# A change to a kernel

A Trainium2 kernel in Tile. Each change is traced through the code before it is run; then its result is given, and at the end why.

## The inputs

From the reference program:

~~~python
D_MODEL = 1024
BATCH = 1
SEQ = 512
DEPTH = 2
N_RET_HEADS = 4
RET_HEAD_DIM = 128
RET_WIDTH = N_RET_HEADS * RET_HEAD_DIM
POOL_WINDOWS = (2, 4, 8, 16)
POOL_GROUP_DIM = 128
POOL_WIDTH = len(POOL_WINDOWS) * POOL_GROUP_DIM
MIX_WIDTH = RET_WIDTH + POOL_WIDTH
IN_WIDTH = 4 * RET_WIDTH + POOL_WIDTH
CHUNK = 128
ROPE_BASE = 10000.0
CONV_WIDTH = 31
D_FF = -(-8 * D_MODEL // (3 * 256)) * 256
EPS = 1e-6
N_EVEN = (DEPTH + 1) // 2
N_ODD = DEPTH // 2
kernel_name = "retention_pool_conformer_hybrid"
_drawn_inputs = setup_inputs
def setup_inputs(seed: int = 0) -> dict:
    key = jax.random.key(seed)
    ks = jax.random.split(key, 24)
    f32 = jnp.float32
    def dense(k, shape, fan_in):
        return jax.random.normal(k, shape, f32) * (fan_in ** -0.5)
    def gain(k, shape):
        return 1.0 + 0.05 * jax.random.normal(k, shape, f32)
    def bias(k, shape):
        return 0.01 * jax.random.normal(k, shape, f32)
    return {
        "x": jax.random.normal(ks[0], (BATCH, SEQ, D_MODEL), f32),
        "positions": jnp.broadcast_to(jnp.arange(SEQ, dtype=jnp.int32), (BATCH, SEQ)),
        "mixer_norm_g": gain(ks[1], (DEPTH, D_MODEL)),
        "ffn_norm_g": gain(ks[2], (DEPTH, D_MODEL)),
        "final_norm_g": gain(ks[3], (D_MODEL,)),
        "ret_w_in": dense(ks[4], (N_EVEN, D_MODEL, IN_WIDTH), D_MODEL),
        "ret_norm_g": gain(ks[5], (N_EVEN, RET_WIDTH)),
        "pool_w": dense(ks[6], (N_EVEN, len(POOL_WINDOWS), POOL_GROUP_DIM, POOL_GROUP_DIM), POOL_GROUP_DIM),
        "pool_scale": gain(ks[7], (N_EVEN, POOL_WIDTH)),
        "mix_w_out": dense(ks[8], (N_EVEN, MIX_WIDTH, D_MODEL), MIX_WIDTH),
        "conv_w_pw1": dense(ks[9], (N_ODD, D_MODEL, 2 * D_MODEL), D_MODEL),
        "conv_b_pw1": bias(ks[10], (N_ODD, 2 * D_MODEL)),
        "conv_w_dw": dense(ks[11], (N_ODD, CONV_WIDTH, D_MODEL), CONV_WIDTH),
        "conv_b_dw": bias(ks[12], (N_ODD, D_MODEL)),
        "conv_ln_g": gain(ks[13], (N_ODD, D_MODEL)),
        "conv_ln_b": bias(ks[14], (N_ODD, D_MODEL)),
        "conv_w_pw2": dense(ks[15], (N_ODD, D_MODEL, D_MODEL), D_MODEL),
        "conv_b_pw2": bias(ks[16], (N_ODD, D_MODEL)),
        "ffn_w_gate": dense(ks[17], (DEPTH, D_MODEL, D_FF), D_MODEL),
        "ffn_w_up": dense(ks[18], (DEPTH, D_MODEL, D_FF), D_MODEL),
        "ffn_w_down": dense(ks[19], (DEPTH, D_FF, D_MODEL), D_FF),
    }
def setup_inputs(seed=0):
    import zlib
    import numpy as np
    out = dict(_drawn_inputs(seed))
    spreads = {}
    factors = {'ret_norm_g': 2.747,
     'conv_b_pw1': 8.0,
     'conv_b_dw': 6.593,
     'conv_ln_b': 22.095,
     'conv_b_pw2': 8.0,
     'pool_scale': 2.719,
     'conv_ln_g': 3.551}
    for name, (base, spread) in spreads.items():
        noise = np.random.default_rng([zlib.crc32(name.encode()), seed]).standard_normal(out[name].shape)
        drawn = base * np.exp(spread * noise) if base else spread * noise
        out[name] = __import__('jax').numpy.asarray(drawn.astype(out[name].dtype))
    for name, factor in factors.items():
        out[name] = (out[name] * factor).astype(out[name].dtype)
    return out
~~~

## The kernel

This version passes the check below. Parts that the changes do not touch are left out, as marked.

~~~python
import itertools
from contextlib import ExitStack
import numpy as np
import concourse.bass as bass
import concourse.tile as tile
from concourse import mybir
from concourse._compat import with_exitstack
F32 = mybir.dt.float32
F32R = mybir.dt.float32r
I32 = mybir.dt.int32
AF = mybir.ActivationFunctionType
ALU = mybir.AluOpType
PSUM = bass.MemoryType.PSUM
P = 128
D = 1024
S = 512
KT = D // P
NT = S // P
H = 4
DFF = 2816
FT = DFF // P
FH = FT // 2
NSTD = 4
GROUPS = [range(h + i, h + j) for h in (0, FH) for i, j in ((0, 3), (3, 7), (7, 11))]
CW = 31
EPS = 1e-6
CHUNK = 2048
AHEAD = 1
WARM = 10
FULL = slice(0, S)
NDVE = 2
HALVES = (slice(0, S // 2), slice(S // 2, S))
_VEC = {}
# ... lines 34 to 38 left out
NVEC = _at
_CON = {}
# ... lines 41 to 44 left out
NCON = _at
TWO_PI = 6.283185307179586476925286766559
S1 = 2048.0
MAGIC = 12582912.0
# ... lines 49 to 68 left out
def trunk(ctx: ExitStack, tc: tile.TileContext, a: dict):
    nc = tc.nc
    const = ctx.enter_context(tc.tile_pool(name="const", bufs=1))
    sm = ctx.enter_context(tc.tile_pool(name="sm", bufs=2))
    res = ctx.enter_context(tc.tile_pool(name="res", bufs=1))
    wp = ctx.enter_context(tc.tile_pool(name="wp", bufs=AHEAD + 1))
    xp = ctx.enter_context(tc.tile_pool(name="xp", bufs=1))
    wk = ctx.enter_context(tc.tile_pool(name="wk", bufs=2))
    pmm = ctx.enter_context(tc.tile_pool(name="pmm", bufs=3, space=PSUM))
    paux = ctx.enter_context(tc.tile_pool(name="paux", bufs=2, space=PSUM))
    vec = const.tile([P, NVEC], F32, name="vec")
    con = const.tile([P, NCON], F32, name="con")
    vg = const.tile([P, KT], F32, name="vg")
    def V(name, i=0, n=1):
        o, _ = _VEC[name]
        return vec[:, o + i:o + i + n]
    def C(name, i=0, n=None):
        o, w = _CON[name]
        return con[:, o + i:o + i + (w if n is None else n)]
    warm = sm.tile([P, 1], F32, tag="warm", name="warm", bufs=1)
    nc.vector.memset(warm, 0.0)
    nc.scalar.activation(warm, warm, AF.Identity)
    nc.sync.dma_start(vg, a["vec"][:, :KT])
    ident = C("ident")
    ones = C("ones")
    zero = wk.tile([P, S], mybir.dt.bfloat16, tag="act", name="zero")
    nc.vector.memset(zero, 0.0)
    idle = paux.tile([P, S], F32, tag="aux", name="ps_idle")
# ... lines 97 to 102 left out
    for layer in range(2):
        if layer:
            plan += [("w_pw1", i, 8, 256) for i in range(8)]
            plan += [("w_pw2", i, 4, 512) for i in range(2)] + [("w_pw2", i, 8, 256) for i in (2, 3)]
        plan += [(f"w_gu{layer}", i, 8, 256) for i in range(NSTD)]
    ready = {}
    state = {"started": 0, "next": 0, "used": 0}
    raws = {}
    halved = {("w_pw1", 6), ("w_pw1", 7), ("w_pw2", 0), ("w_pw2", 1)}
    def start_load():
        i = state["started"]
        if i >= len(plan):
            return
        state["started"] += 1
        name, j, kt, c = plan[i]
        raw = wp.tile([P, CHUNK], F32, tag="wr", name=f"wr{i}", bufs=AHEAD + 1)
        if i == 0:
            for k in range(KT):
                s = slice(k * c, (k + 1) * c)
                nc.sync.dma_start(X[:, k, :], xT[k])
                nc.sync.dma_start(raw[:, s], a[name][j][:, s])
            nc.sync.dma_start(con, a["con"])
        elif (name, c) == ("w_pw2", 512):
            for q in range(2):
                nc.sync.dma_start(raw.rearrange("p (k c) -> p k c", c=c)[:, :, 256 * q:256 * (q + 1)],
                                  a[name][q].rearrange("p (k c) -> p k c", c=256)[:, kt * j:kt * (j + 1), :])
        else:
            pieces = 4 if i == 1 else 1
            step = kt * c // pieces
            for k in range(pieces):
                s = slice(k * step, (k + 1) * step)
                nc.sync.dma_start(raw[:, s], a[name][j][:, s])
        raws[i] = raw
    BESIDE = (48, 16)
    def split_tiles(i, beside=False):
        t = wp.tile([P, P + 2 * CHUNK], F32R, tag=f"w{i % 2}", name=f"w{i}", bufs=1)
        at = [P + n * CHUNK - (BESIDE[n] if beside else 0) for n in range(2)]
        return [t[:, x:x + CHUNK] for x in at]
    def split_load(pieces=1, apart=False):
        i = state["next"]
        if i >= len(plan):
            return
        if i not in raws:
            start_load()
        state["next"] += 1
        name, j, kt, c = plan[i]
        n = kt * c
        raw = raws.pop(i)
        wh, wl = split_tiles(i, (name, j) in halved)
        ready[(name, j)] = (wh[:, :n].rearrange("p (k c) -> p k c", c=c),
                            wl[:, :n].rearrange("p (k c) -> p k c", c=c))
        pieces = KT if i == 0 else 4 if i == 1 else pieces
        step = n // pieces
        for k in range(pieces):
# ... lines 157 to 163 left out
            yield
    def chunk(name, j, ahead=AHEAD):
        i = state["used"]
        assert plan[i][:2] == (name, j), (plan[i], name, j)
        state["used"] += 1
        while state["next"] <= min(i + ahead, len(plan) - 1):
            for _ in split_load():
                pass
        return ready.pop((name, j))
    def mm3(out, wh, wl, xh, xl, start, stop):
        nc.tensor.matmul(out, lhsT=wh, rhs=xh, start=start, stop=False)
        nc.tensor.matmul(out, lhsT=wh, rhs=xl, start=False, stop=False)
        nc.tensor.matmul(out, lhsT=wl, rhs=xh, start=False, stop=stop)
    def feature_major(ps, wh, wl, xh, xl, cols=FULL, between={}, ks=range(KT)):
        for k in ks:
            if k in between:
                between[k]()
            for i in range(2):
                c = slice(i * P, (i + 1) * P)
                mm3(ps[:, i, cols], wh[:, k, c], wl[:, k, c], xh[k][:, cols], xl[k][:, cols], k == 0, k == KT - 1)
    def high_first(ps, wh, wl, xh, xl, cols, ks, k0=0):
        for low in range(2):
            for k in ks:
                for i in range(2):
                    c = slice(i * P, (i + 1) * P)
                    o = ps[:, i, cols]
                    if low:
                        nc.tensor.matmul(o, lhsT=wh[:, k - k0, c], rhs=xl[k][:, cols], start=False, stop=k == KT - 1)
                    else:
                        nc.tensor.matmul(o, lhsT=wh[:, k - k0, c], rhs=xh[k][:, cols], start=k == 0, stop=False)
                        nc.tensor.matmul(o, lhsT=wl[:, k - k0, c], rhs=xh[k][:, cols], start=False, stop=False)
    def split_scaled(h, l, src, scale):
        nc.scalar.activation(h, src, AF.Identity, scale=scale)
        nc.vector.scalar_tensor_tensor(l, src, scale, h.bitcast(F32), ALU.mult, ALU.subtract)
    def split(h, l, src):
        nc.scalar.copy(h, src)
        nc.vector.tensor_tensor(l, src, h.bitcast(F32), ALU.subtract)
    X = res.tile([P, KT, S], F32, name="X")
    xT = a["xT"].rearrange("(k p) s -> k p s", p=P)
    xin = None
    xgh = [None] * KT
    xgl = [None] * KT
    def norm_input(k, gain, acc, pool=None):
        pool = pool or xp
        xgh[k] = pool.tile([P, S], F32R, tag=f"xgh{k}", name=f"xgh{k}")
        xgl[k] = pool.tile([P, S], F32R, tag=f"xgl{k}", name=f"xgl{k}")
        split_scaled(xgh[k], xgl[k], X[:, k, :], gain)
        if acc is not None:
            square(k, acc)
    def square(k, acc):
        if k == 0:
            nc.scalar.activation(acc, X[:, 0, :], AF.Square)
        else:
            sq = wk.tile([P, S], F32, tag="sq", name=f"sq{k}")
            nc.scalar.activation(sq, X[:, k, :], AF.Square)
            nc.vector.tensor_tensor(acc, acc, sq, ALU.add)
    def rsqrt(hv, n, tag, pool=None):
        pool = pool or sm
        y = pool.tile([P, n], F32, tag=f"rs_y{tag}", name="rs_y")
        t = pool.tile([P, n], F32, tag=f"rs_t{tag}", name="rs_t")
        half = pool.tile([P, n], I32, tag=f"rs_i{tag}", name="rs_i")
        nc.vector.tensor_single_scalar(half, hv.bitcast(I32), 1, ALU.logical_shift_right)
        nc.vector.tensor_scalar(y.bitcast(I32), half, -1.0, float(0x5F3759DF - (1 << 22) - (1 << 31)), ALU.mult, ALU.add)
        for _ in range(3):
            nc.vector.tensor_tensor(t, y, y, ALU.mult)
            nc.vector.tensor_tensor(t, t, hv, ALU.mult)
            nc.vector.scalar_tensor_tensor(y, t, 1.5, y, ALU.subtract, ALU.mult)
        return y
    def token_sums(acc, cols=FULL):
        ps = paux.tile([P, S], F32, tag="aux", name="ps_ms")
        n = (cols.stop - cols.start) // P
        for t in range(n):
            at = cols.start + t * P
            nc.tensor.matmul(ps[:, t:t + 1], lhsT=acc[:, at:at + P], rhs=ones, start=True, stop=True)
        return ps[:, :n]
    def spread(v, name, out=None):
        n = v.shape[1]
        ps = paux.tile([P, S], F32, tag="aux", name=f"ps_{name}")
        for t in range(n):
            nc.tensor.matmul(ps[:, t * P:(t + 1) * P], lhsT=v[:, t:t + 1].to_broadcast([P, P]),
                             rhs=ident, start=True, stop=True)
        if out is None:
            out = wk.tile([P, n * P], F32, tag=f"bc_{name}", name=f"bc_{name}", bufs=1)
        nc.scalar.copy(out, ps[:, :n * P])
        return out
    def inv_rms(acc):
        v = sm.tile([P, NT], F32, tag="ms", name="ms")
        nc.vector.tensor_scalar(v, token_sums(acc), 0.5 / D, 0.5 * EPS, ALU.mult, ALU.add)
        return rsqrt(v, NT, "a4")
    def new_acc():
        return wk.tile([P, S], F32, tag="acc", name="acc", bufs=1)
    def pair(name):
        return pmm.tile([P, 2, S], F32, tag="mm", name=name)
    def add_residual(j, ps, gain=None, acc=None, bias=None, sign=ALU.add):
# ... lines 258 to 271 left out
    def both(ap):
        return ap.unsqueeze(1).to_broadcast([P, 2, S])
    def mixer():
        nonlocal xin
        with ExitStack() as m:
            mx = m.enter_context(tc.tile_pool(name="mx", bufs=1, reuse_waits="tile"))
# ... lines 278 to 280 left out
            HP, HS = P // 2, S // 2
            posi = mx.tile([P, HS], I32, tag="u", name="posi")
# ... lines 283 to 285 left out
            qk = [xp.tile([P, S], F32, tag=f"xgh{i}", name=f"qk{i}") for i in range(8)]
# ... lines 287 to 296 left out
            ang = mx.tile([P, HS], F32, tag="win", name="ang", bufs=2)
            kq = mx.tile([P, HS], F32, tag="win", name="kq", bufs=2)
            cosr = mx.tile([P, S], F32, name="cosr")
            sinr = mx.tile([P, S], F32, name="sinr")
# ... lines 301 to 318 left out
            for j in range(4):
# ... lines 320 to 322 left out
                for i in range(2):
                    q = qk[2 * j + i]
                    b = wk.tile([P, S], F32, tag="act", name="rot")
# ... lines 326 to 330 left out
            dec = mx.tile([P, H, S], F32, name="dec")
            nc.sync.dma_start(dec, a["dec"].rearrange("h p s -> p h s"))
            pw = wk.tile([P, 4, P], F32, tag="gu", name="pw")
            pwh = mx.tile([P, 4, P], F32R, name="pwh")
            pwl = mx.tile([P, 4, P], F32R, name="pwl")
# ... lines 336 to 339 left out
            for g in range(4):
                mh[4 + g] = mx.tile([P, S], F32R, name=f"mh{4 + g}")
                ml[4 + g] = mx.tile([P, S], F32R, name=f"ml{4 + g}")
            def pool_group(gi, ps):
                w = (2, 4, 8, 16)[gi]
                u = mx.tile([P, P + S], F32, tag="u", name="u")[:, :16 + S]
# ... lines 346 to 348 left out
                while d < w:
                    nxt = mx.tile([P, P + S], F32, tag="win", name="win", bufs=2)[:, :16 + S]
# ... lines 351 to 353 left out
                y = wk.tile([P, S], F32, tag="act", name="y")
# ... lines 355 to 357 left out
                yh = mx.tile([P, S], F32R, tag="yh", name="yh")
                yl = mx.tile([P, S], F32R, tag="yl", name="yl")
                split(yh, yl, y)
                po = paux.tile([P, S], F32, tag="aux", name=f"ps_p{gi}")
# ... lines 362 to 386 left out
            v = [xp.tile([P, S], F32, tag=f"xgl{t}", name=f"v{t}") for t in range(NT)]
            token_major("v", lambda t, ps: nc.vector.tensor_scalar_mul(v[t], ps, rtok[:, t:t + 1]))
            pos_ = [pair(f"ps_o{i}") for i in range(2)]
            for h in range(H):
                sT = []
                for j in range(NT):
                    n = S - j * P
                    ps = paux.tile([P, S], F32, tag="aux", name=f"ps_s{h}{j}")
                    nc.tensor.matmul(ps[:, :n], lhsT=qk[4 + h][:, j * P:(j + 1) * P], rhs=qk[h][:, j * P:],
                                     start=True, stop=True)
                    s = mx.tile([P, n], F32, tag=f"sT{j}", name=f"sT{h}{j}", bufs=2)
# ... lines 398 to 404 left out
            ret = [xp.tile([P, S], F32, tag=f"xgl{t}", name=f"ret{t}") for t in range(NT)]
            st = mx.tile([P, NT * H, 6], F32, name="st")
            ag = mx.tile([P, NT * H, 2], F32, name="ag")
# ... lines 408 to 416 left out
            var = mx.tile([P, NT * H], F32, name="var")
# ... lines 418 to 423 left out
            def gate(t, ps):
                sg = xp.tile([P, S], F32, tag=f"xgl{4 + t}", name=f"sg{t}")
                nc.scalar.activation(sg, ps, AF.Silu, scale=rtok[:, t:t + 1])
                nc.vector.tensor_tensor(ret[t], ret[t], sg, ALU.mult)
            token_major("g", gate)
            acc = new_acc()
            for j2 in range(2):
                ws = [chunk("w_o", 2 * j2 + jj) for jj in range(2)]
                pss = [pair(f"ps_wo{2 * j2 + jj}") for jj in range(2)]
                for ks in ((4, 5, 6, 7), (0, 1, 2, 3)):
                    for jj in range(2):
                        wh, wl = ws[jj]
                        for k in ks:
                            if mh[k] is None:
                                pt = paux.tile([P, S], F32, tag="aux", name=f"ps_t{k}")
                                for t in range(NT):
                                    nc.tensor.transpose(pt[:, t * P:(t + 1) * P], ret[t][:, k * P:(k + 1) * P], ident)
                                mh[k] = mx.tile([P, S], F32R, tag=f"xgh{k}", name=f"mh{k}")
                                ml[k] = mx.tile([P, S], F32R, tag=f"xgl{k}", name=f"ml{k}")
# ... lines 443 to 449 left out
    def ffn(layer, acc, gain):
        with tc.tile_pool(name=f"fx{layer}", bufs=1, reuse_waits="tile") as fx, \
                tc.tile_pool(name=f"fl{layer}", bufs=1, reuse_waits="tile") as fl, \
                tc.tile_pool(name=f"fh{layer}", bufs=1, reuse_waits="tile") as fh, \
                tc.tile_pool(name=f"fe{layer}", bufs=1, reuse_waits="tile") as fe, \
                tc.tile_pool(name=f"ff{layer}", bufs=1, reuse_waits="tile") as ff, \
                tc.manual_schedule(engines={mybir.EngineType.PE, mybir.EngineType.DVE, mybir.EngineType.Activation}):
            for pool, n in ((fe, P - BESIDE[0]), (ff, BESIDE[0] - BESIDE[1])):
                gap = pool.tile([P, n], F32, tag="gap", name=f"gap{layer}")
                nc.vector.memset(gap[:1, :1], 0.0)
            return ffn_in(layer, acc, gain, fx, fl, fh, fe, ff)
    def ffn_in(layer, acc, gain, fx, fl, fh, fe, ff):
        A, B = HALVES
        HS = S // 2
        Q = 4 * P
        row = {}
# ... lines 466 to 471 left out
        def load_gu(f):
            if NSTD <= f < FT:
                raw_g[f] = wp.tile([P, CHUNK], F32, tag="wr", name=f"wg{layer}_{f}", bufs=AHEAD + 1)
                nc.sync.dma_start(raw_g[f], a[f"w_gu{layer}"][f])
        def load_dn(s):
            if s >= len(steps):
                return
            n, j = steps[s]
            k = len(GROUPS[n]) * P
            half, at = GROUPS[n][0] // FH, GROUPS[n][0] % FH * P
            raw_d[s] = fx.tile([P, 2, 4 * P], F32, tag="dr", name=f"dr{layer}_{s}", bufs=2)
            for i in range(2):
                nc.sync.dma_start(raw_d[s][:, i, :k], a[f"w_dn{layer}"][8 * half + 2 * j + i][:, at:at + k])
        def block(t, half, r):
            return t.rearrange("p (h k r c) -> p h k r c", h=2, k=4, r=2)[:, half, :, r, :]
        def plain_parts(f):
            raw = raw_g[f].rearrange("p (k r c) -> p k r c", k=8, r=2)
            for at, k in ((slice(0, 8), slice(0, 2 * Q)), (slice(4, 8), slice(2 * Q, 3 * Q))):
                yield raw[:, at, 0 if k.start == 0 else 1, :], k
        def three(ap):
            return ap.rearrange("p (k c) -> p k c", c=P)
        def plain_hi(f):
            if f >= FT:
                return
            if f % 2 == NSTD % 2:
                t = [q.tile([P, 3 * Q], F32R, tag=g, name=f"{g}{layer}_{f}") for q, g in ((fe, "eh"), (ff, "el"))]
            else:
                t = [x[:, :3 * Q] for x in split_tiles(base + NSTD - 1, True)]
            plain[f] = t
            for raw, c in plain_parts(f):
                nc.scalar.copy(three(t[0][:, c]), raw)
        def plain_lo(f):
            if f < FT:
                h, l = plain[f]
                for raw, c in plain_parts(f):
                    nc.vector.tensor_tensor(three(l[:, c]), raw, three(h[:, c].bitcast(F32)), ALU.subtract)
        def add_up(f):
            if f < FT:
                a11, a21, a12, a22 = [block(raw_g[f], half, r) for half in range(2) for r in range(2)]
                for o, i in ((a22, a21), (a21, a11), (a11, a22), (a12, a11)):
                    nc.vector.tensor_tensor(o, o, i, ALU.add)
        SUMS = {1: (1, 1), 2: (0, 0), 3: (0, 1), 4: (1, 0)}
        def sums_hi(f, i):
            if f >= FT:
                return
            if f not in sums:
                sums[f] = split_tiles(base + NSTD, True)
            nc.scalar.copy(block(sums[f][0], *SUMS[i]), block(raw_g[f], *SUMS[i]))
        def sums_lo(f):
            if f < FT:
                h, l = sums[f]
                nc.vector.tensor_tensor(l, raw_g[f], h.bitcast(F32), ALU.subtract)
        def dn_tiles(s):
            if s in dn or s >= len(steps):
                return
            late = s >= FT - first and (s - FT + first) % 2 == 0
            if layer and s >= len(steps) - 2:
                dn[s] = split_tiles(base + s, True)
            elif late:
                dn[s] = [q.tile([P, 3 * Q], F32R, tag=g, name=f"{g}{layer}d{s}")[:, i:i + 2 * Q]
                         for q, g, i in zip((fe, ff), ("eh", "el"), BESIDE)]
            else:
                dn[s] = [fx.tile([P, 2 * Q], F32R, tag=g, name=f"{g}{layer}d{s}") for g in ("dh", "dl")]
        def dn_part(t, s):
            return t[:, :4 * 2 * P].rearrange("p (i c) -> p i c", i=2)[:, :, :len(GROUPS[steps[s][0]]) * P]
        def dn_hi(s, i):
            if s < len(steps):
                dn_tiles(s)
                nc.scalar.copy(dn_part(dn[s][0], s)[:, i, :], dn_part(raw_d[s].rearrange("p i c -> p (i c)"), s)[:, i, :])
        def dn_lo(s):
            if s < len(steps):
                h, l = [dn_part(x, s) for x in dn[s]]
                nc.vector.tensor_tensor(l, dn_part(raw_d[s].rearrange("p i c -> p (i c)"), s), h.bitcast(F32),
                                        ALU.subtract)
        def weights(s):
            for i in range(2):
                dn_hi(s, i)
            dn_lo(s)
            load_dn(s + 2)
        th, tl, t4 = [None] * 4, [None] * 4, []
        xg, xr = {}, {}
        def scaled(k):
            xg[k] = wk.tile([P, 4, HS], F32, tag="gu", name=f"xg{k}")
            for i in range(2):
                nc.scalar.activation(xg[k][:, 2 * i:2 * i + 2, :], X[:, k + 4 * i, :].rearrange("p (h t) -> p h t", h=2),
                                     AF.Identity, scale=V("ffn_g", 8 * layer + k + 4 * i))
        def combined(k):
            g, r = xg[k], fx.tile([P, 3, HS], F32, tag="xr", name=f"xr{k}")
# ... lines 560 to 563 left out
            if k % 2 == 0:
                t4.append(fx.tile([P, 2, HS], F32, tag="hl", name=f"t4_{k}", bufs=8))
            nc.vector.scalar_tensor_tensor(t4[k // 2][:, k % 2, :], r[:, 1, :], -1.0, b21, ALU.mult, ALU.subtract)
            th[k] = fh.tile([P, 3 * HS], F32R, tag=f"th{k}", name=f"th{layer}_{k}")
            tl[k] = fl.tile([P, 3 * HS], F32R, tag=f"tl{k}", name=f"tl{layer}_{k}")
            xr[k] = r.rearrange("p b t -> p (b t)")
            nc.scalar.copy(th[k], xr[k])
        def combined_lo(k):
            nc.vector.tensor_tensor(tl[k], xr[k], th[k].bitcast(F32), ALU.subtract)
        def last_operand():
            for k in range(4):
                split(xgh[k][:, B], xgl[k][:, B], t4[k // 2][:, k % 2, :])
        def product(out, w, xs, first):
            h, l = w
            for k in range(4):
                xh, xl = xs(k)
                for n, (u, v) in enumerate(((h, xh), (h, xl), (l, xh))):
                    nc.tensor.matmul(out, lhsT=u[:, k, :], rhs=v, start=first and k == 0 and n == 0,
                                     stop=k == 3 and n == 2, skip_group_check=True)
        def plain_of(f, i):
            return [three(x)[:, 4 * i:4 * i + 4, :] for x in plain[f]]
        def sum_of(f, i):
            return [block(x, *SUMS[i]) for x in sums[f]]
        def whole(k0, cols):
            return lambda k: (xgh[k0 + k][:, cols], xgl[k0 + k][:, cols])
        def part(i):
            s = slice(i * HS, (i + 1) * HS)
            return lambda k: (th[k][:, s], tl[k][:, s])
        def store_hidden(f, s, t, sign=None):
            if sign is None:
                nc.vector.tensor_tensor(s, s, t, ALU.mult)
            else:
                nc.vector.scalar_tensor_tensor(s, s, sign, t, ALU.mult, ALU.mult)
            hh[f] = fx.tile([P, S], F32R, tag="hh", name=f"hh{f}", bufs=8)
            hl[f] = fx.tile([P, S], F32R, tag="hl", name=f"hl{f}", bufs=8)
            nc.scalar.copy(hh[f], s)
            return lambda: nc.vector.tensor_tensor(hl[f], s, hh[f].bitcast(F32), ALU.subtract)
        def hidden(f, ps):
            t = wk.tile([P, 2, S], F32, tag="gu", name="gu")
            s = wk.tile([P, S], F32, tag="act", name="act")
            nc.vector.tensor_tensor(t, ps, both(row["rb"]), ALU.mult)
            nc.scalar.activation(s, t[:, 0, :], AF.Silu)
            yield
            rest = store_hidden(f, s, t[:, 1, :], -1.0)
            yield
            rest()
            yield
        def down(ps, s, i, ks, cols=FULL, out=None):
            n, j = steps[s]
            g = GROUPS[n]
            wh, wl = [dn_part(x, s)[:, i, :].rearrange("p (k c) -> p k c", c=P) for x in dn[s]]
            for k in ks:
                mm3(ps[:, i, cols] if out is None else out, wh[:, k, :], wl[:, k, :], hh[g[k]][:, cols],
                    hl[g[k]][:, cols], k == 0, k == len(g) - 1)
        def piece(s):
            ps = pair(f"ps_dn{s}")
            for i in range(2):
                down(ps, s, i, range(len(GROUPS[steps[s][0]])))
            return ps
        def add_piece(s, ps, *args):
            add_residual(steps[s][1], ps, *args, sign=ALU.subtract)
        def cycle(f, before):
            s = f - first
            x, y = [pair(f"ps_{n}{f}")[:, 0, :HS] for n in "xy"]
            z = paux.tile([P, S], F32, tag="aux", name=f"ps_z{f}")[:, :HS]
            sn = [wk.tile([P, 2, HS], F32, tag="sq", name=f"sn{i}") for i in range(2)]
            g = wk.tile([P, 2, S], F32, tag="gu", name="gu")
            sil = wk.tile([P, S], F32, tag="act", name="act")
# ... lines 632 to 670 left out
        ps = [pair("ps_gu0")]
# ... lines 672 to 729 left out
        before = lambda: add_piece(0, p0)
# ... lines 731 to 733 left out
        ps = piece(s0 - 1)
        before()
        weights(s0)
        before = lambda: add_piece(s0 - 1, ps)
# ... lines 738 to 753 left out
    def finish(s0, before, steps, acc, weights, piece, add_piece, down):
        A, B = HALVES
        HS = S // 2
        pts, stats = {}, {}
        def squared(k, cols):
            sq = wk.tile([P, cols.stop - cols.start], F32, tag="sq", name="sqf")
            nc.scalar.activation(sq, X[:, k, cols], AF.Square)
            return sq
        def add_squares(sq, cols):
            nc.vector.tensor_tensor(acc[:, cols], acc[:, cols], sq, ALU.add)
        def gains(ks, cols):
            for k in ks:
                nc.scalar.activation(X[:, k, cols], X[:, k, cols], AF.Identity, scale=V("fin_g", k))
        def half_piece(ps, s, i, cols):
            down(ps, s, i, range(4), cols, ps[:, i, :])
        def bank(ps):
            return ps.rearrange("p (i t) -> p i t", i=2)
        def tail_add(ps, s, cols, tiles=(0, 1)):
            j = 2 * steps[s][1]
            x = X[:, j + tiles[0]:j + tiles[-1] + 1, cols]
            nc.vector.tensor_tensor(x, x, ps[:, tiles[0]:tiles[-1] + 1, :], ALU.subtract)
        def turn(t, ks):
            if t not in pts:
                pts[t] = pair(f"ps_x{t}")
            for k in ks:
                nc.tensor.transpose(pts[t][:, k // 4, k % 4 * P:(k % 4 + 1) * P], X[:, k, t * P:(t + 1) * P], ident)
        def sums(cols, parts, first=True, last=True):
            if first:
                stats[cols.start] = paux.tile([P, S], F32, tag="aux", name="ps_fs")
            for t in range(2):
                for n, src in enumerate(parts):
                    nc.tensor.matmul(stats[cols.start][:, t:t + 1], lhsT=src[:, t * P:(t + 1) * P], rhs=ones,
                                     start=first and n == 0 and t == 0, stop=last and n == len(parts) - 1, skip_group_check=True)
        def row_rsqrt(cols):
            v = sm.tile([P, 2], F32, tag="ms2", name="ms")
            nc.vector.tensor_scalar(v, stats[cols.start][:, :2], 0.5 / D, 0.5 * EPS, ALU.mult, ALU.add)
            return rsqrt(v, 2, "a2")
        def scale_row(t, i, r, vector):
            o = wk.tile([P, S], F32, tag=("act", "gu")[vector], name="o")
            src, r = pts[t][:, i, :], r[:, t % 2:t % 2 + 1]
            if vector:
                nc.vector.tensor_scalar_mul(o, src, r)
            else:
                nc.scalar.mul(o, src, r)
            nc.sync.dma_start(a["out"][t * P:(t + 1) * P, i * S:(i + 1) * S], o)
        pss = [piece(s0)]
# ... lines 800 to 818 left out
        pc = bank(paux.tile([P, S], F32, tag="aux", name="ps_tc"))
# ... lines 820 to 822 left out
        sqa = [squared(k, A) for k in (6, 7)]
        pb = bank(pair("ps_tb")[:, 0, :])
        half_piece(pb, s0 + 2, 0, B)
        half_piece(pb, s0 + 2, 1, B)
        gains((2, 3), FULL)
        gains((4, 5, 6, 7), A)
        sums(A, [acc[:, A]] + sqa)
# ... lines 830 to 833 left out
        pd = [bank(paux.tile([P, S], F32, tag="aux", name=f"ps_td{i}")) for i in range(2)]
# ... lines 835 to 852 left out
        sums(B, [sq7], first=False)
# ... lines 854 to 861 left out
    def conv(acc):
        with ExitStack() as m:
            cx = m.enter_context(tc.tile_pool(name="cx", bufs=1, reuse_waits="tile"))
            cw = m.enter_context(tc.tile_pool(name="cw", bufs=2, reuse_waits="tile"))
            W = CW + S
            HS = S // 2
            d = cx.tile([P, KT, S], F32, name="d")
            zl = cx.tile([P, KT, S], F32R, name="zl")
            zh = cx.tile([P, KT, S], F32R, name="zh")
            dsum = new_acc()
            mus = cx.tile([P, S], F32, name="mus")
            lrs = cx.tile([P, S], F32, name="lrs")
            us, Rs, dgs = {}, {}, {}
            late = {4: zh, 5: zl}
            def gated(j, ps, cols, between=lambda: None):
                n = cols.stop - cols.start
                if j not in us:
                    us[j] = cw.tile([P, W], F32, tag="uv" if j < NDVE else "u", name=f"u{j}")
                    nc.vector.memset(us[j][:, :CW], 0.0)
                t = wk.tile([P, 2, n], F32, tag="gu", name="gu")
                s = wk.tile([P, n], F32, tag="act", name="act")
                nc.vector.tensor_tensor(t, ps[:, :, cols], rb[:, cols].unsqueeze(1).to_broadcast([P, 2, n]), ALU.mult)
                nc.scalar.activation(s, t[:, 1, :], AF.Sigmoid, bias=V("b_pw1", 8 + j))
                between()
                nc.vector.scalar_tensor_tensor(us[j][:, CW + cols.start:CW + cols.stop], t[:, 0, :], V("b_pw1", j), s,
                                               ALU.add, ALU.mult)
            def to_rows(j, cols):
                if j not in Rs:
                    Rs[j] = (cw.tile([P, 4, 28 + S], F32, tag="R", name=f"R{j}") if j not in late else
                             late[j].rearrange("p k t -> p (k t)")[:, :4 * (28 + S)].bitcast(F32)
                             .rearrange("p (i t) -> p i t", i=4))
                    dgs[j] = cw.tile([P, 4, 8, 32], F32, tag="dg", name=f"dg{j}")
                    nc.gpsimd.tensor_tensor(
                        dgs[j].rearrange("p i g c -> p (i g) c"),
                        V("dw", 32 * j, 32).unsqueeze(2).to_broadcast([P, 32, 32]),
                        C("mask32").unsqueeze(1).to_broadcast([P, 32, 32]), ALU.mult)
                lo, hi = cols.start + 28 if cols.start else 0, cols.stop + 28
                for q in range(4):
                    nc.sync.dma_start(Rs[j][32 * q:32 * q + 32, :, lo:hi],
                                      us[j][:, q + lo:q + hi])
            def conv_tile(j, cols, between={}):
                ps = paux.tile([P, S], F32, tag="aux", name=f"ps_c{j}")
                n = cols.stop - cols.start
                for g in range(8):
                    if g in between:
                        between[g]()
                    for i in range(4):
                        nc.tensor.matmul(ps[32 * i:32 * i + 32, :n], lhsT=dgs[j][:, i, g, :],
                                         rhs=Rs[j][:, i, 4 * g + cols.start:4 * g + cols.stop],
                                         start=g == 0, stop=g == 7, skip_group_check=True)
                return ps[:, :n]
            PV = (NDVE, NDVE + 1)
            s1 = dsum
            s2 = cx.tile([P, S], F32, name="s2")
            piv = mus
            def bias_tile(j, ps):
                nc.scalar.activation(d[:, j, :], ps, AF.Identity, bias=V("b_dw", j))
            def second_sums(j, cols, between=lambda: None):
                sq = s2 if j == PV[0] else wk.tile([P, cols.stop - cols.start], F32, tag="sq", name="sqc")
                nc.scalar.activation(sq, d[:, j, cols], AF.Square)
                between()
                if j != PV[0]:
                    nc.vector.tensor_tensor(s2[:, cols], s2[:, cols], sq, ALU.add)
            def pivot_tile(j, ps, cols):
                dj = d[:, j, cols]
                nc.vector.scalar_tensor_tensor(dj, ps, V("b_dw", j), piv[:, cols], ALU.add, ALU.subtract)
                nc.vector.tensor_tensor(s1[:, cols], s1[:, cols], dj, ALU.add)
                second_sums(j, cols)
            def two(ap):
                return ap.unsqueeze(1).to_broadcast([P, 2, HS])
            def stats(cols):
                p1, p2 = token_sums(s1, cols), token_sums(s2, cols)
                mean = sm.tile([P, 2], F32, tag="lm", name="mean", bufs=1)
                var = sm.tile([P, 2], F32, tag="lv", name="var", bufs=1)
                t = sm.tile([P, 2], F32, tag="lt", name="msq", bufs=1)
                nc.vector.tensor_scalar_mul(mean, p1, 1.0 / D)
                nc.vector.tensor_scalar(var, p2, 0.5 / D, 0.5 * EPS, ALU.mult, ALU.add)
                nc.vector.scalar_tensor_tensor(t, mean, 0.5, mean, ALU.mult, ALU.mult)
                nc.vector.tensor_tensor(var, var, t, ALU.subtract)
                return mean, rsqrt(var, 2, "a2")
            def centre(j, cols):
                dj = d[:, j:j + 2, cols]
                nc.vector.tensor_tensor(dj, dj, two(mus[:, cols]), ALU.subtract)
            def swish(j, cols):
                dj = d[:, j:j + 2, cols]
                nc.vector.tensor_tensor(dj, dj, two(lrs[:, cols]), ALU.mult)
                for i in (j, j + 1):
                    nc.scalar.activation(d[:, i, cols], d[:, i, cols], AF.Silu, scale=V("ln_g", i), bias=V("ln_b", i))
            def split_z(j, cols):
                dj = d[:, j:j + 2, cols]
                nc.scalar.copy(zh[:, j:j + 2, cols], dj)
                nc.vector.tensor_tensor(zl[:, j:j + 2, cols], dj, zh[:, j:j + 2, cols].bitcast(F32), ALU.subtract)
            row = {}
            def pivot_sum():
                nc.vector.tensor_tensor(dsum, d[:, PV[0], :], d[:, PV[1], :], ALU.add)
                row["sum"] = token_sums(dsum)
            def pivot_mean():
                row["piv"] = sm.tile([P, NT], F32, tag="lp", name="piv", bufs=1)
                nc.vector.tensor_scalar_mul(row["piv"], row["sum"], 1.0 / (2 * P))
            def into_sums(j, between=lambda: None):
                dj = d[:, j, :]
                nc.vector.tensor_tensor(dj, dj, piv, ALU.subtract)
                if j not in PV:
                    nc.vector.tensor_tensor(s1, s1, dj, ALU.add)
                second_sums(j, FULL, between)
            taps = iter([(j, q) for j in range(NDVE) for q in range(CW)])
            def some_taps(n):
                for j, q in itertools.islice(taps, n):
                    o, src = d[:, j, :], us[j][:, 1 + q:1 + q + S]
                    if q == 0:
                        nc.vector.tensor_scalar(o, src, V("dwc", CW * j), V("b_dw", j), ALU.mult, ALU.add)
                    else:
                        nc.vector.scalar_tensor_tensor(o, src, V("dwc", CW * j + q), o, ALU.mult, ALU.add)
            A, B = HALVES
            zhs = [zh[:, k, :] for k in range(KT)]
            zls = [zl[:, k, :] for k in range(KT)]
            def note(name, f, *args):
                row[name] = f(*args)
            def split_next(pieces=1):
                for _ in split_load(pieces):
                    pass
            def split_hi():
                load = split_load(1, True)
                next(load)
                return load
            def split_lo(load):
                for _ in load:
                    pass
                start_load()
            def one_tap():
                some_taps(1)
            def proj(j, between={}):
                pss[j] = pair(f"ps_pw{j}")
                feature_major(pss[j], *chunk("w_pw1", j, 0), xgh, xgl, between=between)
            def out_proj(w, j, cols):
                for i, q in enumerate((q0, q1)):
                    c = slice(2 * P * i, 2 * P * (i + 1))
                    high_first(q, w[0][:, :, c], w[1][:, :, c], zhs, zls, cols, range(j, j + 2), j // 4 * 4)
            pss = {}
            with tc.manual_schedule(engines={mybir.EngineType.PE, mybir.EngineType.DVE, mybir.EngineType.Activation,
                                             mybir.EngineType.SP}):
                start_load()
                split_next()
                start_load()
                start_load()
                proj(0, {5: lambda: note("r", inv_rms, acc)})
                hi = split_hi()
                proj(1, {1: lambda: note("rb", spread, row["r"], "rms")})
                rb = row["rb"]
                split_lo(hi)
                gated(0, pss[0], FULL)
                some_taps(7)
                hi = split_hi()
                proj(2)
                some_taps(1)
                gated(1, pss[1], FULL, one_tap)
                split_lo(hi)
                some_taps(8)
                hi = split_hi()
                proj(3)
                some_taps(1)
                gated(2, pss[2], FULL, one_tap)
                to_rows(2, FULL)
                split_lo(hi)
                some_taps(8)
                hi = split_hi()
                proj(4)
                some_taps(1)
                gated(3, pss[3], FULL, one_tap)
                to_rows(3, FULL)
                split_lo(hi)
                some_taps(8)
                hi = split_hi()
                c2 = conv_tile(2, FULL)
                some_taps(1)
                gated(4, pss[4], FULL, one_tap)
                split_lo(hi)
                to_rows(4, FULL)
                proj(5)
                bias_tile(2, c2)
                some_taps(14)
                hi = split_hi()
                c3 = conv_tile(3, FULL)
                some_taps(1)
                gated(5, pss[5], FULL, one_tap)
                split_lo(hi)
                some_taps(3)
                to_rows(5, FULL)
                bias_tile(3, c3)
                p6, p7 = [pair(f"ps_pw{j}") for j in (6, 7)]
                w6 = chunk("w_pw1", 6, 0)
                feature_major(p6, *w6, xgh, xgl, A, {4: lambda: (pivot_sum(), some_taps(2), pivot_mean(), some_taps(3)),
                                                     7: lambda: spread(row["piv"], "mu", piv)})
                nc.vector.scalar_tensor_tensor(s1, piv, -2.0, dsum, ALU.mult, ALU.add)
                c4 = conv_tile(4, FULL)
                gated(6, p6, A, one_tap)
                to_rows(6, A)
                for i in PV:
                    into_sums(i, one_tap)
                w7 = chunk("w_pw1", 7, 0)
                feature_major(p7, *w7, xgh, xgl, A)
                some_taps(NDVE * CW)
                into_sums(0)
                into_sums(1)
                pivot_tile(4, c4, FULL)
                c5 = conv_tile(5, FULL)
                gated(7, p7, A)
                to_rows(7, A)
                c6 = conv_tile(6, A)
                pivot_tile(5, c5, FULL)
                c7 = conv_tile(7, A)
                pivot_tile(6, c6, A)
                pivot_tile(7, c7, A)
                feature_major(p6, *w6, xgh, xgl, B, {2: lambda: note("A", stats, A),
                                                     5: lambda: spread(row["A"][0], "mu", mus[:, A])})
                gated(6, p6, B, lambda: centre(0, A))
                to_rows(6, B)
                hi = split_hi()
                feature_major(p7, *w7, xgh, xgl, B, {0: lambda: spread(row["A"][1], "lrs", lrs[:, A])})
                swish(0, A)
                centre(2, A)
                swish(2, A)
                split_lo(hi)
                split_z(0, A)
                centre(4, A)
                gated(7, p7, B, lambda: centre(6, A))
                to_rows(7, B)
                hi = split_hi()
                split_z(2, A)
                c6 = conv_tile(6, B)
                swish(4, A)
                split_lo(hi)
                pivot_tile(6, c6, B)
                swish(6, A)
                w0 = chunk("w_pw2", 0, 0)
                w1 = chunk("w_pw2", 1, 0)
                q0, q1 = [pair(f"ps_p2{j}") for j in range(2)]
                out_proj(w0, 0, A)
                split_z(4, A)
                c7 = conv_tile(7, B)
                split_z(6, A)
                out_proj(w0, 2, A)
                pivot_tile(7, c7, B)
                out_proj(w1, 4, A)
                note("B", stats, B)
                out_proj(w1, 6, A)
                spread(row["B"][0], "mu", mus[:, B])
                spread(row["B"][1], "lrs", lrs[:, B])
                centre(0, B)
                swish(0, B)
                centre(2, B)
                swish(2, B)
                centre(4, B)
                split_z(0, B)
                swish(4, B)
                centre(6, B)
                split_z(2, B)
                swish(6, B)
                split_z(4, B)
                split_z(6, B)
                for w, j in ((w0, 0), (w0, 2), (w1, 4), (w1, 6)):
                    out_proj(w, j, B)
                split_next(4)
            nacc = new_acc()
            for j in range(4):
                ps = (q0, q1)[j] if j < 2 else pair(f"ps_p2{j}")
                if j >= 2:
                    feature_major(ps, *chunk("w_pw2", j, 0 if j == 2 else AHEAD), zhs, zls)
                add_residual(j, ps, lambda k: V("ffn_g", 8 + k), nacc, bias=lambda k: V("b_pw2", k))
            return nacc
    acc = mixer()
    acc = ffn(0, acc, lambda k: V("mix_g", 8 + k))
    acc = conv(acc)
    acc = ffn(1, acc, None)
def _chunks(w, cols, kt=None):
    K, M = w.shape
    kt = K // P if kt is None else kt
    n = K // (kt * P)
    a = w.reshape(n, kt, P, M // cols, cols).transpose(0, 3, 2, 1, 4)
    return np.ascontiguousarray(a).reshape(n * (M // cols), P, kt * cols)
def _paired(a, b):
    K, M = a.shape
    return np.stack([a.reshape(K, M // P, P), b.reshape(K, M // P, P)], 2).reshape(K, 2 * M)
def _cols(v):
    return np.asarray(v).reshape(-1, P).T
def _constants():
# ... lines 1148 to 1155 left out
    con[:, _CON["invf"][0]] = np.tile(inv.astype(f), 2)
# ... lines 1157 to 1164 left out
def kernel(**inputs):
# ... lines 1166 to 1194 left out
    for name, v in ins.items():
        v = np.ascontiguousarray(v)
        arrays[f"in_{name}"] = v
        args[name] = nc.dram_tensor(f"in_{name}", v.shape, mybir.dt.from_np(v.dtype), kind="ExternalInput").ap()
    args["out"] = nc.dram_tensor("out_0", (S, D), F32, kind="ExternalOutput").ap()
# ... lines 1200 to 1204 left out
~~~

## The check

Each version is built for the chip and then run in the instruction-level simulator with its race detector on. The run must end, and the outputs must be finite and agree with the reference within bounds. A version can fail by a data race, a semaphore race, a deadlock, NaN or inf, wrong values, a read of memory that it has not written, or a refusal by the build. The simulator fills memory that was never written with NaN and refuses most reads of bytes that still belong to an earlier tile. Tile gives a tile its slot at its first write; tiles of one tag take their slots in the order in which the code first writes them, while other ready work may be reordered; a deadlock over slots is found when the kernel is built.

## Change 1, to the kernel above

~~~diff
--- before.py
+++ after.py
@@ -108,7 +108,7 @@
     ready = {}
     state = {"started": 0, "next": 0, "used": 0}
     raws = {}
-    halved = {("w_pw1", 6), ("w_pw1", 7), ("w_pw2", 0), ("w_pw2", 1)}
+    halved = {("w_pw2", 0), ("w_pw2", 1)}
     def start_load():
         i = state["started"]
         if i >= len(plan):
@@ -1048,65 +1048,58 @@
                 some_taps(3)
                 to_rows(5, FULL)
                 bias_tile(3, c3)
-                p6, p7 = [pair(f"ps_pw{j}") for j in (6, 7)]
-                w6 = chunk("w_pw1", 6, 0)
-                feature_major(p6, *w6, xgh, xgl, A, {4: lambda: (pivot_sum(), some_taps(2), pivot_mean(), some_taps(3)),
-                                                     7: lambda: spread(row["piv"], "mu", piv)})
+                proj(6, {4: lambda: (pivot_sum(), some_taps(2), pivot_mean(), some_taps(3)),
+                         7: lambda: spread(row["piv"], "mu", piv)})
+                hi = split_hi()
                 nc.vector.scalar_tensor_tensor(s1, piv, -2.0, dsum, ALU.mult, ALU.add)
                 c4 = conv_tile(4, FULL)
-                gated(6, p6, A, one_tap)
-                to_rows(6, A)
                 for i in PV:
                     into_sums(i, one_tap)
-                w7 = chunk("w_pw1", 7, 0)
-                feature_major(p7, *w7, xgh, xgl, A)
+                gated(6, pss[6], FULL, one_tap)
+                to_rows(6, FULL)
+                split_lo(hi)
+                proj(7)
                 some_taps(NDVE * CW)
                 into_sums(0)
                 into_sums(1)
                 pivot_tile(4, c4, FULL)
                 c5 = conv_tile(5, FULL)
-                gated(7, p7, A)
-                to_rows(7, A)
+                gated(7, pss[7], FULL)
+                for cols in HALVES:
+                    to_rows(7, cols)
+                nc.scalar.activation(warm, warm, AF.Silu)
+                split_next()
                 c6 = conv_tile(6, A)
                 pivot_tile(5, c5, FULL)
                 c7 = conv_tile(7, A)
                 pivot_tile(6, c6, A)
                 pivot_tile(7, c7, A)
-                feature_major(p6, *w6, xgh, xgl, B, {2: lambda: note("A", stats, A),
-                                                     5: lambda: spread(row["A"][0], "mu", mus[:, A])})
-                gated(6, p6, B, lambda: centre(0, A))
-                to_rows(6, B)
-                hi = split_hi()
-                feature_major(p7, *w7, xgh, xgl, B, {0: lambda: spread(row["A"][1], "lrs", lrs[:, A])})
+                c6 = conv_tile(6, B, {3: lambda: note("A", stats, A), 7: lambda: spread(row["A"][0], "mu", mus[:, A])})
+                centre(0, A)
+                c7 = conv_tile(7, B, {2: lambda: spread(row["A"][1], "lrs", lrs[:, A])})
                 swish(0, A)
                 centre(2, A)
                 swish(2, A)
-                split_lo(hi)
+                pivot_tile(6, c6, B)
                 split_z(0, A)
                 centre(4, A)
-                gated(7, p7, B, lambda: centre(6, A))
-                to_rows(7, B)
-                hi = split_hi()
+                swish(4, A)
                 split_z(2, A)
-                c6 = conv_tile(6, B)
-                swish(4, A)
-                split_lo(hi)
-                pivot_tile(6, c6, B)
-                swish(6, A)
+                pivot_tile(7, c7, B)
                 w0 = chunk("w_pw2", 0, 0)
                 w1 = chunk("w_pw2", 1, 0)
                 q0, q1 = [pair(f"ps_p2{j}") for j in range(2)]
                 out_proj(w0, 0, A)
+                out_proj(w0, 2, A)
+                centre(6, A)
+                swish(6, A)
                 split_z(4, A)
-                c7 = conv_tile(7, B)
-                split_z(6, A)
-                out_proj(w0, 2, A)
-                pivot_tile(7, c7, B)
+                note("B", stats, B)
                 out_proj(w1, 4, A)
-                note("B", stats, B)
-                out_proj(w1, 6, A)
                 spread(row["B"][0], "mu", mus[:, B])
                 spread(row["B"][1], "lrs", lrs[:, B])
+                split_z(6, A)
+                out_proj(w1, 6, A)
                 centre(0, B)
                 swish(0, B)
                 centre(2, B)
~~~

### Trace

**Step 1. The hunks.**
- `halved` loses `("w_pw1", 6)` and `("w_pw1", 7)`. The column offsets inside tag `w{i % 2}` change for those two chunks.
- `proj(6, ...)` replaces the half-width `p6`. One `pair` (tag `mm`) is live at a time. A `split_hi()` follows it.
- `gated(6)` and `to_rows(6)` become FULL and move behind `into_sums`. `split_lo(hi)` and `proj(7)` follow.
- `gated(7)` becomes FULL, with `to_rows(7)` in two halves, a `warm` Silu and `split_next()`.
- `conv_tile(6, B)` and `conv_tile(7, B)` now run callbacks that take `paux` tiles, tag `aux`.
- `pivot_tile(6, c6, B)`, `pivot_tile(7, c7, B)`, `swish`, `split_z`, `out_proj` and the B stats change order.

**Step 2. Offsets.** Without `beside`, `at` is [128, 2176]. The slices are 128..2176 and 2176..4224 in a tile of 128 + 4096 = 4224 columns. They fit.

**Step 3. Does each split write the right weight slot?** `proj(1)` is issued between `split_hi()` and its `split_lo`, so that split must be chunk 2. Counting on: 3 around `proj(2)`, 4 around `proj(3)`, 5 around `proj(4)`, 6 around `c2`, 7 around `c3`. The new `split_hi()` after `proj(6, ...)` is therefore w_pw2 0, into the slot of pw1 6, whose matmuls are already issued. `split_next()` after `proj(7)` is w_pw2 1, into the slot of pw1 7. Parity matches. Part of `split_load` is left out, but the generator's use bears this out.

**Step 4. Is a load missing?** `split_next()` lacks the `start_load()` that `split_lo` makes, so the raw tile of w_pw2 3 is not started early. `if i not in raws: start_load()` starts it later in `chunk("w_pw2", 3, AHEAD)`. `started` then points at that entry, so the indices agree; only time is lost.

**Step 5. Rows and taps.** `to_rows(6, FULL)` gives lo = 0, hi = 540 and reads up to column 543 of `us[6]`, which is W = 31 + 512 = 543. For tile 7, half A reads up to 3 + 284 = 287 = CW + 256, and half B goes up to 543. `gated(7, pss[7], FULL)` has written them all. Tag `R` has two slots: R6 follows R2, and R7 follows R3, whose convolutions are long issued. `dg6` waits for c4 and `dg7` for c5, both issued earlier. `some_taps(NDVE * CW)` drains the iterator before `into_sums(0)`.

**Step 6. `mm` slots.** Three slots: `pss[6]`, `pss[7]`, then `q0` and `q1`. `gated(6)` and `gated(7)` free the first two before `q0` is written. No shortage here.

**Step 7. `warm`.** `warm` holds a finite value from the memset and the Identity activation; it is read and written in place by ScalarE. Legal and initialised.

**Step 8. `aux` slots up to c7A.** `paux` has bufs=2. `proj(6)` uses `ps_ms` (freed by `pivot_mean`) and `ps_mu` (freed by the ACT copy). c4 and c5 take those two. c6A follows `pivot_tile(4, c4, FULL)`, and c7A follows `pivot_tile(5, c5, FULL)`. Then `pivot_tile(6, c6, A)` and `pivot_tile(7, c7, A)` free both. At most two are live.

**Step 9. c6B with stats inside.** c6B takes one slot at g = 0 and stays live until `pivot_tile(6, c6, B)`. At g = 3, `p1, p2 = token_sums(s1, cols), token_sums(s2, cols)`: p1 takes the second slot, so p2 has none at once. Can p1 be freed without p2? Its only reader is `nc.vector.tensor_scalar_mul(mean, p1, 1.0 / D)`, which needs no p2 and is next on DVE. So PE waits at p2 until the mean is taken, then uses that slot. At g = 7, `spread` of the mean waits for `var` to read p2; that op depends only on earlier work. This place is tight but makes progress. The ACT copy into `mus[:, A]` frees the slot again.

**Step 10. c7B with a spread inside.** c7B takes that freed slot at g = 0. Now live: c6B and c7B, both slots. Before g = 2 the callback runs `spread(row["A"][1], "lrs", lrs[:, A])`, whose `ps_lrs` is a third `aux` tile. Who frees a slot for it?
- c7B: its remaining matmuls g = 2..7 stand behind the spread on PE, and its reader `pivot_tile(7, c7, B)` comes later still.
- c6B: its reader is `pivot_tile(6, c6, B)`. On DVE this stands behind `swish(0, A)`, `centre(2, A)` and `swish(2, A)`.

`swish(0, A)` begins with `nc.vector.tensor_tensor(dj, dj, two(lrs[:, cols]), ALU.mult)`, which needs `lrs[:, A]`. That is written by `nc.scalar.copy(out, ps[:, :n * P])` from `ps_lrs`. The cycle: `ps_lrs` matmul waits for c6B's slot; c6B waits for `pivot_tile(6, c6, B)`; that waits in DVE order for `swish(0, A)`; that waits for `lrs`, which waits for `ps_lrs`.

**Step 11. Can reordering break the cycle?** `pivot_tile(6, c6, B)` has no data dependence on `swish(0, A)`: it uses `piv[:, B]` and d tile 6. Free reordering on DVE would let it pass. The block, however, is in `tc.manual_schedule(engines={PE, DVE, Activation, SP})`, which by its name and by the code's hand interleaving fixes the order written for PE and DVE. The Trainium skill states also that VectorE is strict FIFO, so nothing overtakes at run time. The replaced code called `stats` and `spread` for A inside `feature_major`, when no `aux` convolution tile was open; that freedom is what the change removes.

**Step 12. Later places.** `note("B", stats, B)` comes after `pivot_tile(7, c7, B)`, so both slots would be free. `split_z(4, A)` precedes `out_proj(w1, 4, A)`, and `split_z(6, A)` precedes `out_proj(w1, 6, A)`. All eight tiles enter `s1` and `s2` before each stats half. `mus[:, B]` still holds the pivot when tiles 6 and 7 B use it. No value fault is seen.

**Step 13. Weighing.** The only fault found is the third `aux` tile in c7B while c6B is unread. With DVE order held it is certain on every schedule and should surface over slots at build. The remaining doubt is whether the manual schedule holds DVE strictly to the written order. The forecast is a deadlock.

Verdict before the run: it deadlocks (chance of passing: 20 in 100).

### Result

The version deadlocked.

~~~text
DeadlockException: Deadlock detected!
Tile wr30_6296 (needed by I-6297, InstDMACopy from kernel.py::134) is waiting for a slot of tag 'wr' of pool 'wp' (bufs=2); all of that tag's slots are held by wr28_5594, wr29_6291.
Tile w29_6293 (needed by I-6294, InstTensorCopy from kernel.py::158) is waiting for a slot of tag 'w1' of pool 'wp' (bufs=1); all of that tag's slots are held by w27_5712.
Tile ps_lrs_5870 (needed by I-5871, InstMatmult from kernel.py::243) is waiting for a slot of tag 'aux' of pool 'paux' (bufs=2); all of that tag's slots are held by ps_c6_5796, ps_c7_5861.
If the tiles on a line above must be live at the same time, raise bufs= for their tag or give some of them another tag.
  line 1193, in kernel: with tile.TileContext(nc) as tc:
~~~

## Trying a fix

Step 10 already found this fault. The message's `ps_lrs_5870` is its third `aux` tile, with both slots held by `ps_c6_5796` and `ps_c7_5861`. The `wr30`, `w29` lines likely queue behind it. Reading c6 before `swish(0, A)` on VectorE frees a slot.

~~~diff
--- before.py
+++ after.py
@@ -1077,9 +1077,9 @@
                 c6 = conv_tile(6, B, {3: lambda: note("A", stats, A), 7: lambda: spread(row["A"][0], "mu", mus[:, A])})
                 centre(0, A)
+                pivot_tile(6, c6, B)
                 c7 = conv_tile(7, B, {2: lambda: spread(row["A"][1], "lrs", lrs[:, A])})
                 swish(0, A)
                 centre(2, A)
                 swish(2, A)
-                pivot_tile(6, c6, B)
                 split_z(0, A)
                 centre(4, A)
~~~

`pivot_tile(6, c6, B)` needs only the finished c6 convolution and `mus[:, B]`, which still holds the pivot, so it completes without `lrs`. `ps_lrs` then takes c6's slot beside c7, two live tiles in all. `pivot_tile(7, c7, B)` frees c7 before the B statistics. The weight tiles w26 and w27 are released by the later `out_proj` calls. The remaining risk is a second fault in left-out lines, such as `split_load`, that the deadlock hid. Chance of passing: 88 in 100.

The patched version passed the check.

The run confirms that c6's reader ahead of `swish(0, A)` ends the wait; the patched version was not run on a chip. The patch cures the fault by moving one call and keeps the rest of the change. On VectorE and ScalarE the work of `pivot_tile(6, c6, B)` now stands before the `lrs` copy and `swish(0, A)`. No other printed place needs the same mend.

## Why change 1 failed

The deciding rule is the count `bufs=2` for `aux`, taken with the written order of PE and DVE that `tc.manual_schedule` holds: a third tile can be written only if the reader of one of the first two does not itself wait for it. Before the change, `stats` and `spread` for half A ran inside `feature_major`, whose sums lie in `mm` tiles, so no convolution tile held an `aux` slot.

On a chip. The build stops while the instructions are being ordered, so no program exists and nothing reaches a chip.

The trace in hindsight. The forecast of a deadlock was right, and step 10 decided it. Step 9 rightly let the mean's spread through, since p1 is freed by `mean` alone and p2 by `var`. Step 13 left open whether the manual schedule holds DVE to the written order; the deadlock fits that it did, and moving one call in that order was enough to pass. Step 4's late start of w_pw2 3 likely shows as `wr29_6291`; it is not the cause, since the patched version keeps the same `split_next()`. Steps 3 and 4 rest partly on the left-out lines of `split_load`; the odd numbers 27 and 29 fit step 3's parity count.

To carry over. When work that takes a pool slot is moved into a callback inside a PSUM accumulation under a manual schedule, count the tiles of that tag still unread at that point. If they fill the tag's `bufs`, at least one holder must have a last use that does not wait, through its data or the written order, for something that needs the new tile. In the patched version c7 is still unread when `ps_lrs` is written, and c6's slot is enough.
